# A change to a kernel

A Trainium2 kernel in Tile. Each change is traced through the code before it is run; then its result is given, and at the end why.

## The inputs

From the reference program:

~~~python
D_MODEL = 1024
BATCH = 1
SEQ = 1024
DEPTH = 1
N_MEM = 256
HEAD_DIM = 64
ATTN_WIDTH = D_MODEL // 2
CONV_WIDTH = D_MODEL // 4
XATTN_WIDTH = D_MODEL // 4
N_ATTN_HEADS = ATTN_WIDTH // HEAD_DIM
N_XATTN_HEADS = 4
XATTN_HEAD_DIM = XATTN_WIDTH // N_XATTN_HEADS
MIX_WIDTH = ATTN_WIDTH + CONV_WIDTH + XATTN_WIDTH
IN_PROJ_WIDTH = 3 * ATTN_WIDTH + 3 * CONV_WIDTH + XATTN_WIDTH
DILATED_PATTERNS = ((128, 1), (512, 4), (2048, 16))
CONV_K = 3
D_FF = 4 * D_MODEL
ROPE_THETA = 10000.0
EPS = 1e-6
NEG_INF = -1e30
kernel_name = "hybrid_dilated_attn_shortconv_memxattn_block"
_drawn_inputs = setup_inputs
def setup_inputs(seed: int = 0) -> dict:
    key = jax.random.key(seed)
    ks = jax.random.split(key, 20)
    f32 = jnp.float32
    def w(k, shape, fan_in):
        return jax.random.normal(k, shape, f32) * (fan_in ** -0.5)
    def gain(k, width):
        return 1.0 + 0.05 * jax.random.normal(k, (DEPTH, width), f32)
    x = jax.random.normal(ks[0], (BATCH, SEQ, D_MODEL), f32)
    mem = jax.random.normal(ks[1], (BATCH, N_MEM, D_MODEL), f32)
    offset = jax.random.randint(ks[2], (BATCH, 1), 0, 1024, dtype=jnp.int32)
    positions = offset + jnp.arange(SEQ, dtype=jnp.int32)[None, :]
    return {
        "x": x,
        "mem": mem,
        "positions": positions,
        "g_pre_mix": gain(ks[3], D_MODEL),
        "g_mem": gain(ks[4], D_MODEL),
        "w_in": w(ks[5], (DEPTH, D_MODEL, IN_PROJ_WIDTH), D_MODEL),
        "w_mem_kv": w(ks[6], (DEPTH, D_MODEL, 2 * XATTN_WIDTH), D_MODEL),
        "conv_w": w(ks[7], (DEPTH, CONV_K, CONV_WIDTH), CONV_K),
        "g_attn_out": gain(ks[8], ATTN_WIDTH),
        "g_conv_out": gain(ks[9], CONV_WIDTH),
        "g_xattn_out": gain(ks[10], XATTN_WIDTH),
        "w_out": w(ks[11], (DEPTH, MIX_WIDTH, D_MODEL), MIX_WIDTH),
        "g_post_mix": gain(ks[12], D_MODEL),
        "g_pre_mlp": gain(ks[13], D_MODEL),
        "w_up": w(ks[14], (DEPTH, D_MODEL, D_FF), D_MODEL),
        "w_down": w(ks[15], (DEPTH, D_FF, D_MODEL), D_FF),
        "g_post_mlp": gain(ks[16], D_MODEL),
    }
def setup_inputs(seed=0):
    import zlib
    import numpy as np
    out = dict(_drawn_inputs(seed))
    spreads = {}
    factors = {'g_conv_out': 3.235, 'g_xattn_out': 2.943}
    for name, (base, spread) in spreads.items():
        noise = np.random.default_rng([zlib.crc32(name.encode()), seed]).standard_normal(out[name].shape)
        drawn = base * np.exp(spread * noise) if base else spread * noise
        out[name] = __import__('jax').numpy.asarray(drawn.astype(out[name].dtype))
    for name, factor in factors.items():
        out[name] = (out[name] * factor).astype(out[name].dtype)
    return out
~~~

## The kernel

This version passes the check below. Parts that the changes do not touch are left out, as marked.

~~~python
import math
from contextlib import ExitStack
import numpy as np
import concourse.bass as bass
import concourse.tile as tile
from concourse import mybir
from concourse._compat import with_exitstack
F = mybir.dt.float32
R = mybir.dt.float32r
I = mybir.dt.int32
AF = mybir.ActivationFunctionType
OP = mybir.AluOpType
# ... lines 13 to 15 left out
S = 1024
D = 1024
NS = S // 128
KT = D // 128
# ... lines 20 to 22 left out
BIG = 1e30
TWO_PI = float(np.float32(2.0 * math.pi))
def turns_chunks():
# ... lines 26 to 29 left out
    for n in range(5):
        unit = Fraction(1, 2 ** (14 + 12 * n))
        q = rest // unit
        out.append(float(q * unit))
# ... lines 34 to 36 left out
def hybrid_block(ctx, tc, x, mem, positions, g_pre_mix, g_mem, w_in, w_mem_kv, conv_w, g_attn_out,
# ... lines 38 to 40 left out
    x, mem, w_in, w_mem_kv, conv_w = x[0], mem[0], w_in[0], w_mem_kv[0], conv_w[0]
    w_out, w_up, w_down, out = w_out[0], w_up[0], w_down[0], out[0]
    def pool(name, bufs=1, space=None, side="left"):
        kw = {"space": space} if space is not None else {"side": side}
        return tc.tile_pool(name=name, bufs=bufs, **kw)
    consts = ctx.enter_context(pool("consts"))
    small = ctx.enter_context(pool("small", 3))
    gpool = ctx.enter_context(pool("gains", 1))
    stg = ctx.enter_context(pool("stage", 5))
    dram = ctx.enter_context(pool("scratch", 1, DRAM))
    ps = ctx.enter_context(pool("psum", 1, PSUM))
    y_d = dram.tile([S, D], F, name="y_d")
    x1_d = dram.tile([S, D], F, name="x1_d")
    def stage(cols=1024, name="stage"):
        return stg.tile([128, cols], F, name=name, tag="stage")
    def bank(tag, bufs, cols=512):
        return ps.tile([128, cols], F, name=tag, tag=tag, bufs=bufs)
    def mm_bank(cols=512):
        return bank("mm", 2, cols)
    def pt_bank():
        return bank("pt", 2)
    def s_bank():
        return bank("sc", 1, 1024)
    def ot_bank():
        return bank("ot", 1)
    def tp_bank():
        return bank("tp", 1)
    def copy(o, i, scale=1.0):
        nc.scalar.activation(o, i, AF.Copy, scale=scale)
    def lo_part(lo, src, hi, scale=None):
        if scale is None:
            nc.vector.tensor_sub(lo, src, hi.bitcast(F))
        else:
            nc.vector.scalar_tensor_tensor(lo, src, scale, hi.bitcast(F), op0=OP.mult, op1=OP.subtract)
    def split(hi, lo, src):
        copy(hi, src)
        lo_part(lo, src, hi)
    def mm3(o, a_hi, a_lo, b_hi, b_lo, first, last):
        nc.tensor.matmul(o, a_hi, b_hi, start=first, stop=False)
        nc.tensor.matmul(o, a_hi, b_lo, start=False, stop=False)
        nc.tensor.matmul(o, a_lo, b_hi, start=False, stop=last)
    ident = consts.tile([128, 128], F, name="ident")
    half_neg = consts.tile([128, 1], F, name="half_neg")
# ... lines 84 to 87 left out
        g = gpool.tile([128, 1024], F, name="gain", tag="gain")
        bcast_load(g, src[0], 1024)
        return g
    def rstd(ss, width):
        n = ss.shape[1]
        ms = small.tile([128, n], F, name="ms", tag="ms")
        widths = width if isinstance(width, (list, tuple)) else [width] * n
        i = 0
        while i < n:
            k = i
            while k < n and widths[k] == widths[i]:
                k += 1
            nc.vector.tensor_scalar(ms[:, i:k], ss[:, i:k], 1.0 / widths[i], EPS, op0=OP.mult, op1=OP.add)
            i = k
        r = small.tile([128, n], F, name="rstd", tag="rstd")
        nc.gpsimd.tensor_tensor(r, ms, half_neg.to_broadcast([128, n]), op=OP.pow)
        return r
    def sumsq(acc, src, cols):
        sq = junk.tile([128, 1024], mybir.dt.bfloat16, name="sq", tag="sq")
        nc.scalar.activation(sq[:, :cols], src, AF.Square, accum_out=acc)
    def norm_to(o, src, g, r):
        nc.vector.scalar_tensor_tensor(o, src, r, g, op0=OP.mult, op1=OP.mult)
    def transpose_split(src, hi, lo, col):
        for q in range(2):
            t = pt_bank()
            for i in range(4):
                k = 4 * q + i
                nc.tensor.transpose(t[:, i * 128:(i + 1) * 128], src[:, k * 128:(k + 1) * 128], ident)
            v = t.rearrange("p (k s) -> p k s", k=4)
            split(hi[:, 4 * q:4 * q + 4, col:col + 128], lo[:, 4 * q:4 * q + 4, col:col + 128], v)
    junk = ctx.enter_context(pool("junk", 1))
    hpool = ExitStack()
    ph = hpool.enter_context(pool("hT", 1, side="right"))
    pw = hpool.enter_context(pool("w", 1, side="right"))
    hh = ph.tile([128, KT, S], R, name="hh")
    hl = ph.tile([128, KT, S], R, name="hl")
    apool = ExitStack()
    ac = apool.enter_context(pool("aconst", 1))
    kv = apool.enter_context(pool("kv", 1))
    rp = apool.enter_context(pool("rope", 2))
    pp = apool.enter_context(pool("probs", 1))
    order = [7, 6, 5, 4, 3, 2, 1, 0]
    pos = ac.tile([128, NS], I, name="pos")
    nc.scalar.dma_start(pos, positions[0].rearrange("(t p) -> p t", p=128))
# ... lines 132 to 138 stand in the diff
    xt = {}
    def load_x(st):
        xt[st] = stage(name="xt")
        nc.sync.dma_start(xt[st], x[st * 128:(st + 1) * 128])
    def load_w(src, c0s, width, n_kt):
        cols = width * len(c0s)
        res = []
        for k0 in range(0, KT, n_kt):
            raw = stage(n_kt * cols, name="wraw")
            rv = raw.rearrange("p (k c) -> p k c", k=n_kt)
            for i, c0 in enumerate(c0s):
                nc.sync.dma_start(rv[:, :, i * width:(i + 1) * width],
                                  src[k0 * 128:(k0 + n_kt) * 128, c0:c0 + width].rearrange(
                                      "(k p) c -> p k c", p=128))
            for k in range(n_kt):
                wh = pw.tile([128, 384], R, name="wh", tag="wh", bufs=8)
                wl = pw.tile([128, 384], R, name="wl", tag="wl", bufs=8)
                split(wh[:, :cols], wl[:, :cols], rv[:, k])
                res.append((wh, wl))
        return res
    def load_w_in(j):
        return load_w(w_in, [128 * j, 512 + 128 * j, 1024 + 128 * j], 128, 2)
    load_x(order[0])
    g_pre = gain(g_pre_mix)
    load_x(order[1])
    wj = load_w_in(0)
    def tables():
        t0 = stage(name="tab0").rearrange("p (n t f) -> p n t f", n=4, f=32)
        t1 = stage(name="tab1").rearrange("p (n t f) -> p n t f", n=4, f=32)
        A, A2, T, Ff = t0[:, 0], t0[:, 1], t0[:, 2], t0[:, 3]
        Ii = t1[:, 0].bitcast(I)
        A1 = t1[:, 1].bitcast(R)
        pf = ac.tile([128, NS], F, name="posf")
        nc.vector.tensor_copy(pf, pos)
        nc.vector.tensor_mul(A, pf[:, :, None].to_broadcast([128, NS, 32]),
                             invf[:, None, :].to_broadcast([128, NS, 32]))
        nc.vector.tensor_copy(A1, A)
        a1 = A1.bitcast(F)
        nc.vector.tensor_sub(A2, A, a1)
        c = turns_chunks()
        nc.vector.tensor_scalar(T, a1, c[4], None, op0=OP.mult)
        nc.vector.scalar_tensor_tensor(T, A2, c[3], T, op0=OP.mult, op1=OP.add)
        nc.vector.scalar_tensor_tensor(T, a1, c[3], T, op0=OP.mult, op1=OP.add)
        nc.vector.scalar_tensor_tensor(T, A2, c[2], T, op0=OP.mult, op1=OP.add)
        for a, k in ((a1, 2), (A2, 1), (a1, 1), (A2, 0), (a1, 0)):
            nc.vector.tensor_scalar(Ii, a, c[k], None, op0=OP.mult)
            nc.vector.scalar_tensor_tensor(Ff, a, c[k], Ii, op0=OP.mult, op1=OP.subtract)
            nc.vector.tensor_add(T, T, Ff)
        nc.vector.tensor_copy(Ii, T)
        nc.vector.tensor_sub(T, T, Ii)
        nc.vector.tensor_scalar(T, T, 0.5, -0.5, op0=OP.min, op1=OP.max)
        nc.scalar.activation(sin, T, AF.Sin, scale=TWO_PI)
        nc.vector.tensor_scalar(T, T, 0.25, None, op0=OP.add)
        nc.vector.tensor_copy(Ii, T)
        nc.vector.tensor_sub(T, T, Ii)
        nc.vector.tensor_scalar(T, T, 0.5, -0.5, op0=OP.min, op1=OP.max)
        nc.scalar.activation(cos, T, AF.Sin, scale=TWO_PI)
    tables()
    def norm_x(st):
        ss = small.tile([128, 1], F, name="ss", tag="ss")
        sumsq(ss, xt[st], 1024)
        r = rstd(ss, D)
# ... lines 201 to 237 stand in the diff
        copy(Q[64:128, 1], t[64:128], -0.125)
        lo_part(Q[64:128, 0], t[0:64], Q[0:64, 0], -0.125)
        lo_part(Q[0:64, 1], t[64:128], Q[64:128, 1], -0.125)
        return Q
    def k_parts(t, name="K", bufs=None):
        K = kv.tile([128, 4, 256], R, name=name, tag=name, bufs=bufs or NSETS)
        u, d = slice(0, 64), slice(64, 128)
        copy(K[u, 1], t[u])
        copy(K[d, 3], t[d])
        copy(K[d, 0], t[u])
        copy(K[u, 2], t[d])
        lo_part(K[u, 0], t[u], K[u, 1])
        lo_part(K[d, 1], t[u], K[u, 1])
        lo_part(K[d, 2], t[d], K[d, 3])
        lo_part(K[u, 3], t[d], K[d, 3])
        return K
    def scores(o, Q, q0, K, n, h):
        q = Q[:, h, q0:q0 + 128]
        nc.tensor.matmul(o, q, K[:, 2 * h, :n], start=True, stop=False)
        nc.tensor.matmul(o, q, K[:, 2 * h + 1, :n], start=False, stop=True)
    def pt_parts(t, n):
        th = pp.tile([128, 512], R, name="th", tag="th", bufs=2)
        tl = pp.tile([128, 512], R, name="tl", tag="tl", bufs=2)
        split(th[:, :n], tl[:, :n], t[:, :n])
        return th, tl
    def combine(YT, ot, h):
        a, b = (slice(0, 64), slice(64, 128)) if h == 0 else (slice(64, 128), slice(0, 64))
        tmp = pp.tile([128, 256], F, name="tmp", tag="tmp", bufs=1)
        copy(tmp[a], ot[b, h * 256:(h + 1) * 256])
        nc.vector.tensor_add(YT[a], ot[a, h * 256:(h + 1) * 256], tmp[a])
    def y_store(YT, den, c, e0):
        rd = small.tile([128, 4], F, name="rd", tag="rd")
        nc.vector.reciprocal(rd, den)
        tp = tp_bank()
        for i in range(2):
            nc.tensor.transpose(tp[:, i * 128:(i + 1) * 128], YT[:, i * 128:(i + 1) * 128], ident)
        yo = pp.tile([128, 256], F, name="yo", tag="yo", bufs=1)
        nc.vector.tensor_mul(yo.rearrange("p (a b) -> p a b", b=64),
                             tp[:, :256].rearrange("p (a b) -> p a b", b=64),
# ... lines 277 to 337 stand in the diff
    g_m = gain(g_mem)
    for t in range(2):
        mt = stage(name="mt")
        nc.sync.dma_start(mt, mem[t * 128:(t + 1) * 128])
        ss = small.tile([128, 1], F, name="ss", tag="ss")
        sumsq(ss, mt, 1024)
        r = rstd(ss, D)
        norm_to(mt, mt, g_m, r)
        for q in range(2):
            b = pt_bank()
            for i in range(4):
                k = 4 * q + i
                nc.tensor.transpose(b[:, i * 128:(i + 1) * 128], mt[:, k * 128:(k + 1) * 128], ident)
            v = b.rearrange("p (k s) -> p k s", k=4)
            split(mt_h[q][:, :, t * 128:(t + 1) * 128], mt_l[q][:, :, t * 128:(t + 1) * 128], v)
    KM, VM = [], []
    w = load_w(w_mem_kv, [0], 256, 4)
    for pr in range(2):
        b = mm_bank()
        for k in range(KT):
            c0 = pr * 128
            mm3(b[:, :256], w[k][0][:, c0:c0 + 128], w[k][1][:, c0:c0 + 128], mt_h[k // 4][:, k % 4],
                mt_l[k // 4][:, k % 4], k == 0, k == KT - 1)
        KM.append(k_parts(b[:, :256], "KM", 2))
    w = load_w(w_mem_kv, [256], 256, 4)
    for t in range(2):
        b = mm_bank()
        for k in range(KT):
            mm3(b[:, :256], mt_h[k // 4][:, k % 4, t * 128:(t + 1) * 128],
                mt_l[k // 4][:, k % 4, t * 128:(t + 1) * 128], w[k][0][:, :256], w[k][1][:, :256],
                k == 0, k == KT - 1)
# ... lines 369 to 395 stand in the diff
            for hd in range(4):
# ... lines 397 to 460 stand in the diff
    ol = po.tile([128, KT, D], R, name="ol")
    for k in range(KT):
        raw = stage(name="woraw")
        nc.sync.dma_start(raw, w_out[k * 128:(k + 1) * 128])
        split(oh[:, k], ol[:, k], raw)
    yt = bpool.enter_context(pool("yT", 2))
    hpool.close()
    mpool = ExitStack()
    p2 = mpool.enter_context(pool("h2T", 1, side="right"))
    h2h = p2.tile([128, KT, S], R, name="h2h")
    h2l = p2.tile([128, KT, S], R, name="h2l")
    pwu = mpool.enter_context(pool("wu", 2, side="right"))
    g_y = gpool.tile([128, 1024], F, name="gy", tag="gain")
    bcast_load(g_y[:, 0:512], g_attn_out[0], 512)
    bcast_load(g_y[:, 512:768], g_conv_out[0], 256)
    bcast_load(g_y[:, 768:1024], g_xattn_out[0], 256)
    gx = bpool.enter_context(pool("gx", 1))
    g_pm = gx.tile([128, 1024], F, name="g_pm")
    bcast_load(g_pm, g_pre_mlp[0], 1024)
# ... lines 480 to 489 stand in the diff
        r = rstd(ss, [512, 256, 256])
        for n, (e0, wd) in enumerate(groups):
            norm_to(y[:, e0:e0 + wd], y[:, e0:e0 + wd], g_y[:, e0:e0 + wd], r[:, n:n + 1])
# ... lines 493 to 499 stand in the diff
                    k == 0, k == KT - 1)
        ss = small.tile([128, 2], F, name="ss2", tag="ss2")
        ob = stage(name="ob")
        for h in range(2):
            sumsq(ss[:, h:h + 1], o[h], 512)
        s1 = small.tile([128, 1], F, name="s1", tag="s1")
        nc.vector.tensor_add(s1, ss[:, 0:1], ss[:, 1:2])
        r = rstd(s1, D)
# ... lines 508 to 521 stand in the diff
    acc = pa.tile([128, NS, D], F, name="acc")
    pf = mpool.enter_context(pool("f", 1))
    pd = mpool.enter_context(pool("wd", 1))
    TCH = 4
    for c in range(FF // 128 // TCH):
        f = []
        for t in range(TCH):
            ff = c * TCH + t
            raw = stage(name="wuraw")
            nc.sync.dma_start(raw.rearrange("p (k c) -> p k c", k=KT),
                              w_up[:, ff * 128:(ff + 1) * 128].rearrange("(k p) c -> p k c", p=128))
            uh = pwu.tile([128, KT, 128], R, name="uh", tag="uh")
            ul = pwu.tile([128, KT, 128], R, name="ul", tag="ul")
            split(uh, ul, raw.rearrange("p (k c) -> p k c", k=KT))
            for half in range(2):
                cl = slice(half * 512, (half + 1) * 512)
                b = mm_bank()
                for k in range(KT):
                    mm3(b, uh[:, k], ul[:, k], h2h[:, k, cl], h2l[:, k, cl], k == 0, k == KT - 1)
                fr = pf.tile([128, 512], F, name="fr", tag="fr", bufs=2)
                nc.scalar.activation(fr, b, AF.Relu)
                nc.vector.scalar_tensor_tensor(fr, b, 0.0, fr, op0=OP.max, op1=OP.mult)
                fh = pf.tile([128, 512], R, name="fh", tag="fh", bufs=2 * TCH)
                fl = pf.tile([128, 512], R, name="fl", tag="fl", bufs=2 * TCH)
                split(fh, fl, fr)
                f.append((fh, fl))
        wd = []
        for t in range(TCH):
            ff = c * TCH + t
            raw = stage(name="wdraw")
            nc.sync.dma_start(raw, w_down[ff * 128:(ff + 1) * 128])
            dh = pd.tile([128, 1024], R, name="dh", tag="dh", bufs=TCH)
            dl = pd.tile([128, 1024], R, name="dl", tag="dl", bufs=TCH)
            split(dh, dl, raw)
            wd.append((dh, dl))
        last = c == FF // 128 // TCH - 1
        for st in range(NS):
            half, off = divmod(st, 4)
            for h in range(2):
                cl = slice(h * 512, (h + 1) * 512)
                b = pt_bank()
                for t in range(TCH):
                    fh, fl = f[2 * t + half]
                    mm3(b, fh[:, off * 128:(off + 1) * 128], fl[:, off * 128:(off + 1) * 128], wd[t][0][:, cl],
                        wd[t][1][:, cl], t == 0, t == TCH - 1)
                if c == 0:
                    copy(acc[:, st, cl], b)
                else:
                    nc.vector.tensor_add(acc[:, st, cl], b, acc[:, st, cl])
            if last:
                s1 = small.tile([128, 1], F, name="s1", tag="s1")
                sumsq(s1, acc[:, st], 1024)
                r = rstd(s1, D)
                xr = stage(name="x1r")
                rows = slice(st * 128, (st + 1) * 128)
                nc.sync.dma_start(xr, x1_d[rows])
                norm_to(acc[:, st], acc[:, st], g_po2, r)
                nc.vector.tensor_add(xr, xr, acc[:, st])
                nc.sync.dma_start(out[rows], xr)
    mpool.close()
_INS = ["x", "mem", "positions", "g_pre_mix", "g_mem", "w_in", "w_mem_kv", "conv_w", "g_attn_out", "g_conv_out",
        "g_xattn_out", "w_out", "g_post_mix", "g_pre_mlp", "w_up", "w_down", "g_post_mlp"]
def constants():
    ident = np.eye(128, dtype=np.float32)
    p = np.arange(128)[:, None]
    delta = p - np.arange(S)[None, :] + 7 * 128
    c = ((delta >= 0) & (delta <= 128)).astype(np.int64)
    c += (delta >= 0) & (delta <= 512) & (delta % 4 == 0)
    c += (delta >= 0) & (delta % 16 == 0)
    nbias = np.where(c > 0, -np.log(np.maximum(c, 1).astype(np.float64)), BIG).astype(np.float32)
    e = np.arange(32, dtype=np.float32) * np.float32(2.0) / np.float32(64)
    invf = np.power(np.float32(10000.0), -e).astype(np.float32)
    return {"ident": ident, "nbias": nbias, "invf": invf}
def kernel(**inputs):
    import concourse.bacc as _bacc
    from concourse.bass_utils import run_bass_kernel_spmd as _run
    nc = _bacc.Bacc("TRN2", target_bir_lowering=False, num_devices=1)
    arrays = {n: np.ascontiguousarray(inputs[n]) for n in _INS}
    arrays.update(constants())
# ... lines 601 to 607 stand in the diff
~~~

## The check

Each version is built for the chip and then run in the instruction-level simulator with its race detector on. The run must end, and the outputs must be finite and agree with the reference within bounds. A version can fail by a data race, a semaphore race, a deadlock, NaN or inf, wrong values, a read of memory that it has not written, or a refusal by the build. The simulator fills memory that was never written with NaN and refuses most reads of bytes that still belong to an earlier tile. Tile gives a tile its slot at its first write; tiles of one tag take their slots in the order in which the code first writes them, while other ready work may be reordered; a deadlock over slots is found when the kernel is built.

## Change 1, to the kernel above

~~~diff
--- before.py
+++ after.py
@@ -132,7 +132,7 @@
     invf = ac.tile([128, 32], F, name="invf")
     nc.scalar.dma_start(invf, bass.AP(tensor=invf_in.tensor, offset=invf_in.offset, ap=[[0, 128], [1, 32]]))
     nc.scalar.dma_start(ident, ident_in)
-    taps = ac.tile([128, 2, 3], F, name="taps")
+    taps = consts.tile([128, 2, 3], F, name="taps")
     nbias = ac.tile([128, S], F, name="nbias")
     cos = ac.tile([128, NS, 32], F, name="cos")
     sin = ac.tile([128, NS, 32], F, name="sin")
@@ -201,37 +201,71 @@
         norm_to(xt[st], xt[st], g_pre, r)
         transpose_split(xt[st], hh, hl, st * 128)
     QT, KTl, VT = {}, {}, {}
-    def proj_pair(j, c, w):
-        V = kv.tile([128, 2, 2, 128], R, name="V", tag="V", bufs=NSETS)
-        VT[j, c] = V
-        tp = tp_bank()
-        for i in (0, 1):
+    def rope(p, st):
+        qk = p[:, :256].rearrange("p (a b) -> p a b", b=32)
+        A = rp.tile([128, 8, 32], F, name="ra", tag="ra", bufs=1)
+        B = rp.tile([128, 8, 32], F, name="rb", tag="rb", bufs=1)
+        nc.vector.tensor_mul(A, qk, cos[:, st, None, :].to_broadcast([128, 8, 32]))
+        nc.vector.tensor_mul(B, qk, sin[:, st, None, :].to_broadcast([128, 8, 32]))
+        q = rp.tile([128, 2, 128], F, name="qk", tag="qk", bufs=3)
+        av = A.rearrange("p (a h) b -> p a h b", h=2)
+        bv = B.rearrange("p (a h) b -> p a h b", h=2)
+        qv = q.rearrange("p t (a h b) -> p (t a) h b", h=2, b=32)
+        nc.vector.tensor_sub(qv[:, :, 0], av[:, :, 0], bv[:, :, 1])
+        nc.vector.tensor_add(qv[:, :, 1], av[:, :, 1], bv[:, :, 0])
+        return q
+    def proj_steps(j, c, w, first=False):
+        V = []
+        q = {}
+        banks = {}
+        def mms(i, k0, k1):
             st = 2 * c + i
-            if j == 0:
-                norm_x(st)
-                if st >= 2:
-                    load_x(st - 2) if False else None
-            p = mm_bank()
-            for k in range(KT):
+            if k0 == 0:
+                banks[i] = mm_bank()
+                if not V:
+                    V.append(kv.tile([128, 2, 2, 128], R, name="V", tag="V", bufs=NSETS))
+                    VT[j, c] = V[0]
+            p = banks[i]
+            for k in range(k0, k1):
                 a, b = hh[:, k, st * 128:(st + 1) * 128], hl[:, k, st * 128:(st + 1) * 128]
                 mm3(p[:, :384], a, b, w[k][0], w[k][1], k == 0, k == KT - 1)
-            qk = p[:, :256].rearrange("p (a b) -> p a b", b=32)
-            A = rp.tile([128, 8, 32], F, name="ra", tag="ra")
-            B = rp.tile([128, 8, 32], F, name="rb", tag="rb")
-            nc.vector.tensor_mul(A, qk, cos[:, st, None, :].to_broadcast([128, 8, 32]))
-            nc.vector.tensor_mul(B, qk, sin[:, st, None, :].to_broadcast([128, 8, 32]))
-            q = rp.tile([128, 2, 128], F, name="qk", tag="qk")
-            av = A.rearrange("p (a h) b -> p a h b", h=2)
-            bv = B.rearrange("p (a h) b -> p a h b", h=2)
-            qv = q.rearrange("p t (a h b) -> p (t a) h b", h=2, b=32)
-            nc.vector.tensor_sub(qv[:, :, 0], av[:, :, 0], bv[:, :, 1])
-            nc.vector.tensor_add(qv[:, :, 1], av[:, :, 1], bv[:, :, 0])
-            v = p[:, 256:384].rearrange("p (h e) -> p h e", h=2)
-            split(V[:, i, :, 0:64], V[:, i, :, 64:128], v)
+            if k1 == KT:
+                q[i] = rope(p, st)
+                v = p[:, 256:384].rearrange("p (h e) -> p h e", h=2)
+                split(V[0][:, i, :, 0:64], V[0][:, i, :, 64:128], v)
+        def turn():
+            tp = tp_bank()
             for t in range(2):
-                nc.tensor.transpose(tp[:, t * 256 + i * 128:t * 256 + (i + 1) * 128], q[:, t], ident)
-        QT[j, c] = q_parts(tp[:, 0:256])
-        KTl[j, c] = k_parts(tp[:, 256:512])
+                for i in range(2):
+                    nc.tensor.transpose(tp[:, t * 256 + i * 128:t * 256 + (i + 1) * 128], q[i][:, t], ident)
+            QT[j, c] = q_parts(tp[:, 0:256])
+            KTl[j, c] = k_parts(tp[:, 256:512])
+        steps = []
+        cost = 2 * 3 * 160
+        if c == 0:
+            for k0 in range(0, KT, 2):
+                for i in (1, 0):
+                    steps.append((cost, lambda i=i, k0=k0: mms(i, k0, k0 + 2)))
+        else:
+            for i in (1, 0):
+                for k0 in range(0, KT, 2):
+                    steps.append((cost, lambda i=i, k0=k0: mms(i, k0, k0 + 2)))
+        return steps, (4 * 107, turn)
+    def run(steps):
+        for _, f in steps:
+            f()
+    def weave(main, fill):
+        tm, tf = sum(c for c, _ in main), sum(c for c, _ in fill)
+        dm = df = 0.0
+        n = 0
+        for c, f in main:
+            while n < len(fill) and df * tm <= dm * tf:
+                fill[n][1]()
+                df += fill[n][0]
+                n += 1
+            f()
+            dm += c
+        run(fill[n:])
     def q_parts(t):
         Q = kv.tile([128, 2, 256], R, name="Q", tag="Q", bufs=NSETS)
         copy(Q[0:64, 0], t[0:64], -0.125)
@@ -277,61 +311,85 @@
                              rd[:, :, None].to_broadcast([128, 4, 64]))
         nc.sync.dma_start(y_d[c * 256:(c + 1) * 256, e0:e0 + 128].rearrange("(i p) e -> p i e", p=128),
                           yo.rearrange("p (i e) -> p i e", i=2))
-    def attn(j, c):
-        Q = QT[j, c]
-        den = small.tile([128, 4], F, name="den", tag="den")
-        ot = ot_bank()
-        YT = pp.tile([128, 256], F, name="YT", tag="YT", bufs=2)
-        for h in range(2):
-            P = []
-            for i in range(2):
-                qb = 2 * c + i
-                nk = (qb + 1) * 128
-                s = s_bank()
-                for k0 in range(0, nk, 256):
-                    n = min(256, nk - k0)
-                    scores(s[:, k0:k0 + n], Q, i * 128, KTl[j, k0 // 256], n, h)
-                p = pp.tile([128, 1024], F, name="P", tag="P", bufs=NP)
-                m = small.tile([128, 1], F, name="m", tag="m")
-                off = (7 - qb) * 128
-                nc.vector.tensor_tensor_reduce(out=p[:, :nk], in0=s[:, :nk], in1=nbias[:, off:off + nk],
-                                               op0=OP.add, op1=OP.min, scale=1.0, scalar=3.0e38, accum_out=m)
-                nc.scalar.activation(p[:, :nk], p[:, :nk], AF.Exp, scale=-1.0, bias=m,
-                                     accum_out=den[:, 2 * i + h:2 * i + h + 1])
-                P.append(p)
-            o = ot[:, h * 256:(h + 1) * 256]
-            for kp in range(c + 1):
-                t = pt_bank()
-                V = VT[j, kp]
-                blocks = [(0, 0), (0, 1), (1, 0), (1, 1)] if kp < c else [(0, 0), (0, 1), (1, 1)]
-                for n, (kb, i) in enumerate(blocks):
-                    col = (2 * kp + kb) * 128
-                    nc.tensor.transpose(t[:, n * 128:(n + 1) * 128], P[i][:, col:col + 128], ident)
-                th, tl = pt_parts(t, 128 * len(blocks))
-                lst = kp == c
-                for n, b in enumerate((th, tl)):
-                    nc.tensor.matmul(o, V[:, 0, h], b[:, 0:256], start=(kp == 0 and n == 0), stop=False,
+    def head_steps(j, c, h, shared):
+        P = [None, None]
+        def qk(i):
+            qb = 2 * c + i
+            nk = (qb + 1) * 128
+            if "den" not in shared:
+                shared["den"] = small.tile([128, 4], F, name="den", tag="den")
+            den = shared["den"]
+            s = s_bank()
+            for k0 in range(0, nk, 256):
+                n = min(256, nk - k0)
+                scores(s[:, k0:k0 + n], QT[j, c], i * 128, KTl[j, k0 // 256], n, h)
+            p = pp.tile([128, 1024], F, name="P", tag="P", bufs=NP)
+            m = small.tile([128, 1], F, name="m", tag="m")
+            off = (7 - qb) * 128
+            nc.vector.tensor_tensor_reduce(out=p[:, :nk], in0=s[:, :nk], in1=nbias[:, off:off + nk],
+                                           op0=OP.add, op1=OP.min, scale=1.0, scalar=3.0e38, accum_out=m)
+            nc.scalar.activation(p[:, :nk], p[:, :nk], AF.Exp, scale=-1.0, bias=m,
+                                 accum_out=den[:, 2 * i + h:2 * i + h + 1])
+            P[i] = p
+        parts = {}
+        def turn(kp):
+            t = pt_bank()
+            blocks = [(0, 0), (0, 1), (1, 0), (1, 1)] if kp < c else [(0, 0), (0, 1), (1, 1)]
+            for n, (kb, i) in enumerate(blocks):
+                col = (2 * kp + kb) * 128
+                nc.tensor.transpose(t[:, n * 128:(n + 1) * 128], P[i][:, col:col + 128], ident)
+            parts[kp] = pt_parts(t, 128 * len(blocks))
+        def pv(kp):
+            if kp == 0 and h == 0:
+                shared["ot"] = ot_bank()
+                shared["YT"] = pp.tile([128, 256], F, name="YT", tag="YT", bufs=2)
+            o = shared["ot"][:, h * 256:(h + 1) * 256]
+            V = VT[j, kp]
+            for n, b in enumerate(parts[kp]):
+                nc.tensor.matmul(o, V[:, 0, h], b[:, 0:256], start=(kp == 0 and n == 0), stop=False,
+                                 skip_group_check=True)
+            for n, b in enumerate(parts[kp]):
+                if kp == c:
+                    nc.tensor.matmul(o[:, 128:256], V[:, 1, h], b[:, 256:384], start=False, stop=(n == 1),
                                      skip_group_check=True)
-                for n, b in enumerate((th, tl)):
-                    if lst:
-                        nc.tensor.matmul(o[:, 128:256], V[:, 1, h], b[:, 256:384], start=False, stop=(n == 1),
-                                         skip_group_check=True)
-                    else:
-                        nc.tensor.matmul(o, V[:, 1, h], b[:, 256:512], start=False, stop=False,
-                                         skip_group_check=True)
-            combine(YT, ot, h)
-        y_store(YT, den, c, j * 128)
+                else:
+                    nc.tensor.matmul(o, V[:, 1, h], b[:, 256:512], start=False, stop=False,
+                                     skip_group_check=True)
+            if kp == c:
+                combine(shared["YT"], shared["ot"], h)
+        A = [(220 * (c + 1), lambda i=i: qk(i)) for i in range(2)]
+        B = []
+        for kp in range(c + 1):
+            B.append((428 if kp < c else 321, lambda kp=kp: turn(kp)))
+            if kp:
+                B.append((428, lambda kp=kp: pv(kp - 1)))
+        B.append((428, lambda: pv(c)))
+        return A, B
+    def spread(B, A):
+        n = len(B)
+        return B[:1] + A[:1] + B[1:(n + 1) // 2] + A[1:] + B[(n + 1) // 2:] if n > 1 else A + B
     NSETS = 5
     NP = 4
-    nxt = 2
+    turns = []
+    for n in range(2, 5):
+        load_x(order[n])
+    norm_x(order[0])
+    nrm = 1
     for c in (3, 2, 1, 0):
-        for i in range(2):
-            if nxt < 8:
-                load_x(order[nxt]) if order[nxt] not in xt else None
-                nxt += 1
-        proj_pair(0, c, wj)
+        steps, turn = proj_steps(0, c, wj)
+        for n, (_, f) in enumerate(steps):
+            if n % 4 == 0 and nrm < 8:
+                norm_x(order[nrm])
+                if nrm + 4 < 8:
+                    load_x(order[nrm + 4])
+                nrm += 1
+            f()
+            if n == 1 and turns:
+                turns.pop()[1]()
+        turns.append(turn)
         if c == 3:
             nc.sync.dma_start(nbias, nbias_in)
+    turns.pop()[1]()
     mh = {}
     mt_h = [pp.tile([128, 4, 256], R, name=f"mth{i}", tag="P", bufs=NP) for i in range(2)]
     mt_l = [pp.tile([128, 4, 256], R, name=f"mtl{i}", tag="P", bufs=NP) for i in range(2)]
@@ -369,27 +427,65 @@
         vm = kv.tile([128, 4, 128], R, name="VM", tag="VM", bufs=2)
         split(vm[:, :, 0:64], vm[:, :, 64:128], b[:, :256].rearrange("p (h e) -> p h e", h=4))
         VM.append(vm)
-    for j in range(4):
+    late = []
+    def pair_windows(j):
+        tasks = [(c, h) for c in (3, 2, 1, 0) for h in range(2)]
+        shared = {c: {} for c in range(4)}
+        ab = [head_steps(j, c, h, shared[c]) for c, h in tasks]
+        out = {c: [] for c in range(4)}
+        out[3] += ab[0][0]
+        for n, (c, h) in enumerate(tasks):
+            nxt = ab[n + 1][0] if n + 1 < len(tasks) else []
+            st = spread(ab[n][1], nxt)
+            if late:
+                st = st[:2] + [late.pop()] + st[2:]
+            out[c] += st
+            if h == 1:
+                late.append((214, lambda c=c: y_store(shared[c]["YT"], shared[c]["den"], c, j * 128)))
+        return out
+    for j in range(3):
+        wj = load_w_in(j + 1)
+        win = pair_windows(j)
+        turns = []
         for c in (3, 2, 1, 0):
-            attn(j, c)
-            if j < 3:
-                if c == 3:
-                    wj = load_w_in(j + 1)
-                proj_pair(j + 1, c, wj)
+            steps, turn = proj_steps(j + 1, c, wj)
+            weave(win[c], steps[:2] + turns + steps[2:])
+            turns = [turn]
+        run(turns)
     def proj_t(w, c0, half):
         b = mm_bank()
         for k in range(KT):
             mm3(b, w[k][0][:, c0:c0 + 128], w[k][1][:, c0:c0 + 128], hh[:, k, half * 512:(half + 1) * 512],
                 hl[:, k, half * 512:(half + 1) * 512], k == 0, k == KT - 1)
         return b
-    w = load_w(w_in, [2304], 256, 4)
-    def xattn(c, QX):
-        P = []
-        den = [small.tile([128, 4], F, name=f"den{pr}", tag="den") for pr in range(2)]
-        for i in range(2):
+    def proj_t_steps(w, c0, half, done):
+        bank_ = []
+        def f(k0):
+            if k0 == 0:
+                bank_.append(mm_bank())
+            b = bank_[0]
+            for k in range(k0, k0 + 2):
+                mm3(b, w[k][0][:, c0:c0 + 128], w[k][1][:, c0:c0 + 128], hh[:, k, half * 512:(half + 1) * 512],
+                    hl[:, k, half * 512:(half + 1) * 512], k == 0, k == KT - 1)
+            if k0 + 2 == KT:
+                done(b)
+        return [(6 * 216, lambda k0=k0: f(k0)) for k0 in range(0, KT, 2)]
+    QX = {}
+    def qx_done(pr, half):
+        def f(b):
+            for i in range(2):
+                QX[2 * half + i, pr] = q_parts(b[:, i * 256:(i + 1) * 256])
+        return f
+    def xattn_steps(c):
+        P = [None, None]
+        den = {}
+        def qk(i):
+            if not den:
+                for pr in range(2):
+                    den[pr] = small.tile([128, 4], F, name=f"den{pr}", tag="den")
             s = s_bank()
             for hd in range(4):
-                scores(s[:, hd * 256:(hd + 1) * 256], QX[hd // 2], i * 128, KM[hd // 2], 256, hd % 2)
+                scores(s[:, hd * 256:(hd + 1) * 256], QX[c, hd // 2], i * 128, KM[hd // 2], 256, hd % 2)
             m = small.tile([128, 4], F, name="m4", tag="m4")
             nc.vector.tensor_reduce(m, s.rearrange("p (h k) -> p h k", h=4), axis=AX.X, op=OP.min)
             p = pp.tile([128, 1024], F, name="P", tag="P", bufs=NP)
@@ -397,64 +493,112 @@
                 cl = slice(hd * 256, (hd + 1) * 256)
                 nc.scalar.activation(p[:, cl], s[:, cl], AF.Exp, scale=-1.0, bias=m[:, hd:hd + 1],
                                      accum_out=den[hd // 2][:, 2 * i + hd % 2:2 * i + hd % 2 + 1])
-            P.append(p)
-        for pr in range(2):
-            ot = ot_bank()
-            YT = pp.tile([128, 256], F, name="YT", tag="YT", bufs=2)
-            for h in range(2):
-                hd = 2 * pr + h
-                o = ot[:, h * 256:(h + 1) * 256]
-                t = pt_bank()
-                for kb in range(2):
-                    for i in range(2):
-                        n = 2 * kb + i
-                        nc.tensor.transpose(t[:, n * 128:(n + 1) * 128],
-                                            P[i][:, hd * 256 + kb * 128:hd * 256 + (kb + 1) * 128], ident)
-                th, tl = pt_parts(t, 512)
-                for kb in range(2):
-                    for n, b in enumerate((th, tl)):
-                        nc.tensor.matmul(o, VM[kb][:, hd], b[:, kb * 256:(kb + 1) * 256],
-                                         start=(kb == 0 and n == 0), stop=(kb == 1 and n == 1))
-                combine(YT, ot, h)
-            y_store(YT, den[pr], c, 768 + pr * 128)
-    for half in range(2):
-        q = [proj_t(w, pr * 128, half) for pr in range(2)]
-        parts = {}
-        for i in range(2):
-            for pr in range(2):
-                parts[i, pr] = q_parts(q[pr][:, i * 256:(i + 1) * 256])
-        for i in range(2):
-            xattn(2 * half + i, [parts[i, 0], parts[i, 1]])
+            P[i] = p
+        parts, ot, YT = {}, {}, {}
+        def turn(hd):
+            t = pt_bank()
+            for kb in range(2):
+                for i in range(2):
+                    n = 2 * kb + i
+                    nc.tensor.transpose(t[:, n * 128:(n + 1) * 128],
+                                        P[i][:, hd * 256 + kb * 128:hd * 256 + (kb + 1) * 128], ident)
+            parts[hd] = pt_parts(t, 512)
+        def pv(hd):
+            pr, h = divmod(hd, 2)
+            if h == 0:
+                ot[pr] = ot_bank()
+                YT[pr] = pp.tile([128, 256], F, name="YT", tag="YT", bufs=2)
+            o = ot[pr][:, h * 256:(h + 1) * 256]
+            for kb in range(2):
+                for n, b in enumerate(parts[hd]):
+                    nc.tensor.matmul(o, VM[kb][:, hd], b[:, kb * 256:(kb + 1) * 256],
+                                     start=(kb == 0 and n == 0), stop=(kb == 1 and n == 1))
+            combine(YT[pr], ot[pr], h)
+        A = [(856, lambda i=i: qk(i)) for i in range(2)]
+        B = [(428, lambda: turn(0))]
+        for hd in range(4):
+            if hd < 3:
+                B.append((428, lambda hd=hd: turn(hd + 1)))
+            B.append((428, lambda hd=hd: pv(hd)))
+            if hd == 2:
+                B.append((214, lambda: y_store(YT[0], den[0], c, 768)))
+        return A, B, (214, lambda: y_store(YT[1], den[1], c, 896))
     for i in range(2):
         nc.sync.dma_start(taps[:, i], conv_w[:, i * 128:(i + 1) * 128].rearrange("t p -> p t"))
-    zs = {}
-    for i in range(2):
-        w = load_w(w_in, [1536 + 256 + i * 128, 1536 + 512 + i * 128, 1536 + i * 128], 128, 2)
-        z = stage(name="z")
-        yc = stage(name="yc")
-        for half in range(2):
-            cl = slice(half * 512, (half + 1) * 512)
-            pc = proj_t(w, 0, half)
-            copy(z[:, cl], pc)
-            pu = proj_t(w, 128, half)
-            nc.vector.tensor_mul(z[:, cl], pu, z[:, cl])
-        nc.vector.tensor_scalar(yc, z, taps[:, i, 2:3], None, op0=OP.mult)
-        nc.vector.scalar_tensor_tensor(yc[:, 1:], z[:, :-1], taps[:, i, 1:2], yc[:, 1:], op0=OP.mult, op1=OP.add)
-        nc.vector.scalar_tensor_tensor(yc[:, 2:], z[:, :-2], taps[:, i, 0:1], yc[:, 2:], op0=OP.mult, op1=OP.add)
-        for half in range(2):
-            cl = slice(half * 512, (half + 1) * 512)
-            pb = proj_t(w, 256, half)
-            nc.vector.tensor_mul(yc[:, cl], pb, yc[:, cl])
+    def conv_steps(i, w):
+        z, yc = {}, {}
+        def c_done(half):
+            def f(b):
+                if not z:
+                    z[0] = stage(name="z")
+                copy(z[0][:, half * 512:(half + 1) * 512], b)
+            return f
+        def u_done(half):
+            def f(b):
+                cl = slice(half * 512, (half + 1) * 512)
+                nc.vector.tensor_mul(z[0][:, cl], b, z[0][:, cl])
+                if half:
+                    yc[0] = stage(name="yc")
+                    y, zz = yc[0], z[0]
+                    nc.vector.tensor_scalar(y, zz, taps[:, i, 2:3], None, op0=OP.mult)
+                    nc.vector.scalar_tensor_tensor(y[:, 1:], zz[:, :-1], taps[:, i, 1:2], y[:, 1:],
+                                                   op0=OP.mult, op1=OP.add)
+                    nc.vector.scalar_tensor_tensor(y[:, 2:], zz[:, :-2], taps[:, i, 0:1], y[:, 2:],
+                                                   op0=OP.mult, op1=OP.add)
+            return f
+        def b_done(half):
+            def f(b):
+                cl = slice(half * 512, (half + 1) * 512)
+                nc.vector.tensor_mul(yc[0][:, cl], b, yc[0][:, cl])
+            return f
+        def turn(half):
             b = tp_bank()
             for n in range(4):
                 nc.tensor.transpose(b[:, n * 128:(n + 1) * 128],
-                                    yc[:, half * 512 + n * 128:half * 512 + (n + 1) * 128], ident)
+                                    yc[0][:, half * 512 + n * 128:half * 512 + (n + 1) * 128], ident)
             o = stage(512, name="yco")
             copy(o, b)
             nc.sync.dma_start(
                 y_d[half * 512:(half + 1) * 512, 512 + i * 128:512 + (i + 1) * 128].rearrange(
                     "(t p) e -> p t e", p=128), o.rearrange("p (t e) -> p t e", t=4))
+        steps = []
+        for half in range(2):
+            steps += proj_t_steps(w, 0, half, c_done(half))
+            steps += proj_t_steps(w, 128, half, u_done(half))
+        b0 = proj_t_steps(w, 256, 0, b_done(0))
+        b1 = proj_t_steps(w, 256, 1, b_done(1))
+        return steps + b0 + b1[:1] + [(428, lambda: turn(0))] + b1[1:], (428, lambda: turn(1))
+    def load_conv(i):
+        return load_w(w_in, [1536 + 256 + i * 128, 1536 + 512 + i * 128, 1536 + i * 128], 128, 2)
+    w = load_w(w_in, [2304], 256, 4)
+    win = pair_windows(3)
+    fill = []
+    for half in (1, 0):
+        for pr in range(2):
+            fill.append(proj_t_steps(w, pr * 128, half, qx_done(pr, half)))
+    weave(win[3], fill[0])
+    weave(win[2], fill[1])
+    main = win[1] + win[0]
+    w0 = load_conv(0)
+    conv0, turn0 = conv_steps(0, w0)
+    weave(main, fill[2] + fill[3])
+    xa = [xattn_steps(c) for c in (3, 2, 1, 0)]
+    main = late + xa[0][0]
+    late = []
+    for n in range(4):
+        nxt = xa[n + 1][0] if n < 3 else []
+        B = spread(xa[n][1], nxt)
+        if late:
+            B = B[:2] + [late.pop()] + B[2:]
+        main += B
+        late.append(xa[n][2])
+    main += late
+    weave(main, conv0)
     apool.close()
+    w1 = load_conv(1)
+    conv1, turn1 = conv_steps(1, w1)
+    run(conv1[:2] + [turn0] + conv1[2:])
+    run([turn1])
     bpool = ExitStack()
     po = bpool.enter_context(pool("wout", 1))
     oh = po.tile([128, KT, D], R, name="oh")
@@ -480,10 +624,10 @@
     g_po = gx.tile([128, 1024], F, name="g_po")
     bcast_load(g_po, g_post_mix[0], 1024)
     groups = ((0, 512), (512, 256), (768, 256))
-    for st in range(NS):
-        rows = slice(st * 128, (st + 1) * 128)
+    YP, OB, X1 = {}, {}, {}
+    def y_in(st):
         y = stage(name="y")
-        nc.sync.dma_start(y, y_d[rows])
+        nc.sync.dma_start(y, y_d[st * 128:(st + 1) * 128])
         ss = small.tile([128, 3], F, name="ss3", tag="ss3")
         for n, (e0, wd) in enumerate(groups):
             sumsq(ss[:, n:n + 1], y[:, e0:e0 + wd], wd)
@@ -493,7 +637,14 @@
         yh = yt.tile([128, KT, 128], R, name="yh", tag="yh")
         yl = yt.tile([128, KT, 128], R, name="yl", tag="yl")
         transpose_split(y, yh, yl, 0)
-        o = [mm_bank() for _ in range(2)]
+        YP[st] = yh, yl
+    def y_proj(st):
+        yh, yl = YP[st]
+        if st % 2:
+            o = s_bank()
+            o = [o[:, 0:512], o[:, 512:1024]]
+        else:
+            o = [mm_bank() for _ in range(2)]
         for h in range(2):
             for k in range(KT):
                 mm3(o[h], yh[:, k], yl[:, k], oh[:, k, h * 512:(h + 1) * 512], ol[:, k, h * 512:(h + 1) * 512],
@@ -508,14 +659,24 @@
         for h in range(2):
             norm_to(ob[:, h * 512:(h + 1) * 512], o[h], g_po[:, h * 512:(h + 1) * 512], r)
         xr = stage(name="xr")
-        nc.sync.dma_start(xr, x[rows])
+        nc.sync.dma_start(xr, x[st * 128:(st + 1) * 128])
         nc.vector.tensor_add(xr, xr, ob)
-        nc.sync.dma_start(x1_d[rows], xr)
+        nc.sync.dma_start(x1_d[st * 128:(st + 1) * 128], xr)
         s2 = small.tile([128, 1], F, name="s1b", tag="s1b")
         sumsq(s2, xr, 1024)
         r = rstd(s2, D)
         norm_to(ob, xr, g_pm, r)
-        transpose_split(ob, h2h, h2l, st * 128)
+        OB[st] = ob
+    def h2_turn(st):
+        transpose_split(OB[st], h2h, h2l, st * 128)
+    y_in(0)
+    for st in range(NS):
+        if st < NS - 1:
+            y_in(st + 1)
+        y_proj(st)
+        if st:
+            h2_turn(st - 1)
+    h2_turn(NS - 1)
     bpool.close()
     g_po2 = gain(g_post_mlp)
     pa = mpool.enter_context(pool("acc", 1))
@@ -601,7 +762,7 @@
     args = [nc.dram_tensor(f"in_{n}", a.shape, mybir.dt.from_np(a.dtype), kind="ExternalInput").ap()
             for n, a in arrays.items()]
     o = nc.dram_tensor("out_0", (1, S, D), F, kind="ExternalOutput").ap()
-    with tile.TileContext(nc) as tc:
+    with tile.TileContext(nc) as tc, tc.manual_schedule(engines={mybir.EngineType.PE}):
         hybrid_block(tc, *args, o)
     r = _run(nc, [{f"in_{n}": a for n, a in arrays.items()}], core_ids=[0])
     return r.results[0]["out_0"]
~~~

### Trace

1. Hunks in order.
 - `taps` moves from `ac` to `consts`.
 - `proj_pair` becomes `rope`, `proj_steps`, `run` and `weave`. `ra`/`rb` get 1 slot and `qk` 3. Tags `mm` (2 banks), `tp` (1) and `V`, `Q`, `K` (NSETS) are used.
 - `attn` becomes `head_steps` (tags `den`, `sc`, `P`, `th`, `tl`, `pt`, `ot`, `YT`) and `spread`. The start-up loop is re-ordered over tags `stage`, `mm` and `tp`.
 - `pair_windows` and `late` are added. `proj_t_steps`, `qx_done`, `xattn_steps` and `conv_steps` replace the straight loops.
 - A tail of `weave` calls is added, and `apool.close()` moves ahead of conv 1.
 - The output projection is split into `y_in`, `y_proj` and `h2_turn`, and odd `st` uses `s_bank()`.
 - `tc.manual_schedule(engines={mybir.EngineType.PE})` is added, read here as keeping TensorE in written order.

2. `taps`. It is written by the `nc.sync.dma_start(taps[:, i], ...)` pair and read in `u_done`. Conv 1 reads it after `apool.close()`, so `consts` is the pool that outlives it. Growth in `consts` is 24 bytes of data, and the same amount leaves `ac`. Closed.

3. Start-up: does each projection find its normalised rows?
 - `norm_x(order[0])` writes st 7. For c=3, n=0 normalises st 6 and then `mms` reads st 7; n=4 normalises st 5 and then reads st 6.
 - For c=2 the norms are 4 and 3 and the reads 5 and 4. For c=1 the norms are 2 and 1 and the reads 3 and 2.
 - For c=0, n=0 normalises st 0, then step 0 reads st 1 and step 1 reads st 0. No read precedes its write.
 - Stage slots: `xt` 7,6,5,4,3 fill five. `load_x(order[5])` follows `norm_x(order[1])`, and st 7's tile is released by then. `tab0`, `tab1` and the four `wraw` end without needing any later PE step. Closed.

4. Does `qk` with 3 slots, or `mm` with 2, lock up in `proj_steps`?
 - A chunk produces `q[1]` and `q[0]`. Its `turn` runs after two steps of the next chunk, while the next `rope` comes at step 3 or later. At most two `q` are live.
 - For c=0, `steps` alternates i=1 and i=0, so two `mm` banks are open at once. c=1's banks were freed by `rope` and `split`, which wait on no later PE step.
 - Each accumulation group has its own bank, so one group's start cannot clear another's has-written bits. The Trainium skill (PSUM page) states that the clear covers the whole bank. Closed.

5. V, K and Q in the windows, j to j+1, NSETS=5.
 - Window 3: V[j,3..0] plus V[j+1,3] is 5.
 - Window 2: V[j,3] is finished because both c=3 heads' B lists sit in `out[3]`. V[j,2..0] plus V[j+1,3..2] is 5. Windows 1 and 0 also give 5.
 - K and Q are written one window later by `turns`, so they are no tighter. Closed.

6. `P` with NP=4. `spread(ab[n][1], nxt)` keeps two P of head n and adds two of head n+1. Head n+2 starts only inside head n+1's list. Four at most. `th`/`tl`: the order turn0, turn1, pv0, turn2, pv1 keeps two. `ot` has one bank: `combine` of h=1 precedes the next `pv(0)` with h=0. `y_store` is delayed by `late` to position 2 of the next list, with at most two YT and two `den` live. Closed.

7. `load_conv(0)` is written before `fill[2] + fill[3]`, which still read `w`. Do its `wh` writes (8 slots) block those reads? The splits are on ScalarE and VectorE, which are not in the manual set. They wait for releases that need only PE steps of the fills, and those need no conv weight. It closes as far as `wh` is concerned.

8. Q slots in the tail. `qx_done` runs `QX[2 * half + i, pr] = q_parts(...)` for i=0,1, and `q_parts` takes tag `Q` with `bufs=NSETS`, set by `NSETS = 5`. Eight QX tiles are made. Written order: (2,0),(3,0) | (2,1),(3,1) | (0,0),(1,0) | (0,1),(1,1). Can five slots serve them?
 - win[3], fill[0] ends at about 75% of the window. QT[3,3..0] hold 4. QX(2,0) takes the fifth slot, and QX(3,0) takes QT[3,3]'s, whose last `qk` (c=3, h=1) is in the first half. Fine.
 - win[2], fill[1]: QX(2,1) takes QT[3,2]'s slot. QX(3,1) must wait for QT[3,1], last read by c=1, h=1 inside win[1]. Its `mm` bank stays held meanwhile.
 - main = win[1]+win[0], about 6896 units, with 8 fill steps at eighths. c=1, h=1's second `qk` ends near 1843, about 27%. fill[3] opens its bank at 50%. So fill[1]'s bank frees in time.
 - fill[2] ends: slots hold (2,0),(3,0),(2,1),(3,1) and QT[3,0]. QX(0,0) takes QT[3,0]'s slot once c=0, h=1's `qk` is done. QX(1,0) is the sixth QX tile and finds five unread QX tiles in five slots.

9. Who holds the `mm` banks then? Banks in turn: fill[0] A, fill[1] B, fill[2] A, fill[3] B. A is read by the `q_parts` that writes QX(1,0) from `b[:, 256:512]`, so A is held until that tile has a slot. B is read by the writes of QX(0,1) and QX(1,1), which come later in the same tag, so B is held as well.

10. Next PE work: `weave(main, conv0)` with `main = late + xa[0][0] + ...`. On the first trip `df = dm = 0`, so `df * tm <= dm * tf` is 0 <= 0 and `fill[0][1]()` runs before any main step. That is conv0's step 0, `bank_.append(mm_bank())`, whose matmul is the first write of a fifth `mm` tile. It needs A or B.
 - A needs QX(1,0), which needs a Q slot. The first slots to free are QX(3,0) and QX(3,1), by the c=3 `qk` of xattn.
 - Those matmuls stand after conv0 step 0 in written PE order, and PE is under `manual_schedule`.
 - Could another engine free a slot? Q tiles are read by `lo_part` inside `q_parts` and by the PE scores, and the scores are missing. Could a third `mm` bank exist? `bank("mm", 2, cols)` says two. The cycle is closed: conv0 matmul → bank A → QX(1,0) copy → Q slot → xattn score matmul → conv0 matmul.

11. Would the weights break this chain? conv0 step 0 also needs `wh` of `load_conv(0)`, which is released by the fills. That does not alter the bank dependence.

12. Remaining places.
 - The xattn lists keep two or fewer `th`/`tl`, four P, and `den` at most three.
 - Conv 1 after `apool.close()` uses `hh`, `pw`, `stage`, `mm`, `tp` and `consts`, none of them in `apool`.
 - Output loop: the `s_bank()` halves at 0:512 and 512:1024 are 2 KiB each, so each accumulation group has one bank. `ob` of st-1, y of st+1, `ob` and `xr` of st are four of five stages. `yh` has two slots and holds st and st+1. No fault found.

13. Weighing. The tail asks for a sixth live Q tile while both `mm` banks wait on it and PE's written order puts a new `mm` user first. This does not depend on timing, because the PE order is fixed. Nothing earlier in the trace fails. The forecast is a deadlock over slots, found at the build.

Verdict before the run: it deadlocks (chance of passing: 4 in 100).

### Result

The version deadlocked.

~~~text
DeadlockException: Deadlock detected!
Tile gain_6259 (needed by I-6260, InstDMACopy from kernel.py::86) is waiting for a slot of tag 'gain' (without tag= or offset=, a tile's tag is its name) of pool 'gains' (bufs=1); all of that tag's slots are held by gy_5265.
Tile Q_4192 (needed by I-4193, InstActivation from kernel.py::69) is waiting for a slot of tag 'Q' (without tag= or offset=, a tile's tag is its name) of pool 'kv' (bufs=5); all of that tag's slots are held by Q_3837, Q_3842, Q_4020, Q_4025, Q_4187.
Tile mm_4329 (needed by I-4330, InstMatmult from kernel.py::79) is waiting for a slot of tag 'mm' (without tag= or offset=, a tile's tag is its name) of pool 'psum' (bufs=2); all of that tag's slots are held by mm_4106, mm_4222.
If the tiles on a line above must be live at the same time, raise bufs= for their tag or give some of them another tag.
  line 765, in kernel: with tile.TileContext(nc) as tc, tc.manual_schedule(engines={mybir.EngineType.PE}):
~~~

## Trying a fix

Steps 8 to 10 found it: Q_4192 is QX(1,0), the sixth QX tile for five `Q` slots; mm_4106 and mm_4222 are fill[2]'s and fill[3]'s banks, and mm_4329 is conv0's. Half the QX tiles need other slots: `V` tiles have equal size and retire during window 3.

~~~diff
--- before.py
+++ after.py
@@ -267,6 +267,6 @@
             dm += c
         run(fill[n:])
-    def q_parts(t):
-        Q = kv.tile([128, 2, 256], R, name="Q", tag="Q", bufs=NSETS)
+    def q_parts(t, tag="Q"):
+        Q = kv.tile([128, 2, 256], R, name="Q", tag=tag, bufs=NSETS)
         copy(Q[0:64, 0], t[0:64], -0.125)
         copy(Q[64:128, 1], t[64:128], -0.125)
@@ -475,5 +475,5 @@
         def f(b):
             for i in range(2):
-                QX[2 * half + i, pr] = q_parts(b[:, i * 256:(i + 1) * 256])
+                QX[2 * half + i, pr] = q_parts(b[:, i * 256:(i + 1) * 256], "V" if pr else "Q")
         return f
     def xattn_steps(c):
~~~

Four QX tiles use `Q` and four use `V`; both tags hold 2 KiB tiles in five slots, so space does not grow. The last `Q` tile needs QT[3,1] retired, the last `V` tile V[3,1]; both have their final reads in win[1], before conv0. Both mm banks then drain. The gain line should clear downstream. The remaining risk is a fault hidden behind this one, such as `den` in xattn, whose reciprocals need no PE step. Chance of passing: 80 in 100.

The patched version passed the check.

The run confirms that the deadlock is gone, `den` included; the patched version was not run on a chip. The patch cures the fault: every overlap stays, though `pr = 1` tiles now wait for `V` slots. "Retire during window 3" fits V[3,3]; V[3,2] and V[3,1] retire in windows 2 and 1. The reciprocals of `den` do need a PE step, the score matmuls whose exponentials fill `den`. "Half the QX tiles need other slots": three would do. Eight `Q` slots, 6 KiB more, would not fit in SBUF beside the other open pools.

## Why change 1 failed

The rule that decides the case is the check's: a tile takes its slot at its first write, and tiles of one tag are first written in code order. Under `manual_schedule` a slot whose last reader is a TensorE matmul cannot free ahead of a matmul written before that reader.

Before the change each `half` made four QX tiles, and `xattn` read them before the next half's were written, so five slots sufficed. The gain line is downstream: `gy` is read in the output loop, which comes later.

On a chip. The build stops while the instructions are being ordered, so no program exists and nothing reaches a chip.

The trace in hindsight. Steps 8 to 10 decided it.

Step 12 is false where it says "`den` at most three". In written order the next chunk's `qk` makes two while the current chunk's two and the previous chunk's late `den[1]` await `y_store`: five, against three slots. What protects it is that `nc.vector.reciprocal(rd, den)` needs no PE step written after the `qk` that needs the slot of its `den`, and VectorE is outside the manual set, so it can run early. The patched version keeps that spread between all four chunks and passed.

The result supports the reading that `manual_schedule` fixes PE's written order. The trace did not name the gain line.

To carry over. When straight loops are woven under a fixed PE order, count for each tag the tiles written while the last PE reader of the oldest is still to come, and compare with `bufs`. Where there are more, check whether a matmul written ahead of that reader waits, through a bank or any other slot, for the tile that has no slot. Count a release as late only if its reader also needs a later PE step.
